# A change to a kernel

A Trainium2 kernel in Tile for eight cores. Each change is traced through the code before it is run; then its result is given, and at the end why.

## The inputs

From the reference program:

~~~python
D_MODEL = 1024
BATCH = 1
SEQ = 256
DEPTH = 2
N_MIXERS = 2
N_A_LAYERS = (DEPTH + 1) // 2
N_B_LAYERS = DEPTH // 2
D_FF = ((8 * D_MODEL // 3 + 127) // 128) * 128
CHUNK = 128
A_DIM = 2 * D_MODEL
A_HEADS = 8
A_HEAD_DIM = A_DIM // A_HEADS
POOL_WINDOWS = (2, 4, 8, 16)
B_GROUPS = len(POOL_WINDOWS)
B_DIM = D_MODEL
B_GROUP_DIM = B_DIM // B_GROUPS
EPS = 1e-6
kernel_name = "hybrid_sgu_pool_macaron"
_first_inputs = setup_float32
_narrow_inputs = setup_float32
_drawn_inputs = setup_float32
def setup_float32(seed: int = 0) -> dict:
    key = jax.random.key(0)
    ks = jax.random.split(key, 16)
    f32 = jnp.float32
    nrm = lambda k, shape, fan_in: jax.random.normal(k, shape, f32) * (fan_in ** -0.5)
    gain = lambda k, shape: 1.0 + 0.02 * jax.random.normal(k, shape, f32)
    return {
        "x": jax.random.normal(ks[0], (BATCH, SEQ, D_MODEL), f32),
        "ffn_norm": gain(ks[1], (DEPTH, 2, D_MODEL)),
        "ffn_w_in": nrm(ks[2], (DEPTH, 2, D_MODEL, 2 * D_FF), D_MODEL),
        "ffn_w_out": nrm(ks[3], (DEPTH, 2, D_FF, D_MODEL), D_FF),
        "mix_norm": gain(ks[4], (DEPTH, D_MODEL)),
        "a_w_in": nrm(ks[5], (N_A_LAYERS, D_MODEL, 2 * A_DIM), D_MODEL),
        "a_v_norm": gain(ks[6], (N_A_LAYERS, A_DIM)),
        "a_w_s": nrm(ks[7], (N_A_LAYERS, A_HEADS, CHUNK, CHUNK), CHUNK),
        "a_b_s": 1.0 + 0.02 * jax.random.normal(ks[8], (N_A_LAYERS, A_HEADS, CHUNK), f32),
        "a_w_out": nrm(ks[9], (N_A_LAYERS, A_DIM, D_MODEL), A_DIM),
        "b_w_in": nrm(ks[10], (N_B_LAYERS, D_MODEL, B_DIM), D_MODEL),
        "b_w_grp": nrm(ks[11], (N_B_LAYERS, B_GROUPS, B_GROUP_DIM, B_GROUP_DIM), B_GROUP_DIM),
        "b_scale": gain(ks[12], (N_B_LAYERS, B_DIM)),
        "b_w_out": nrm(ks[13], (N_B_LAYERS, B_DIM, D_MODEL), B_DIM),
        "final_norm": gain(ks[14], (D_MODEL,)),
    }
def setup_float32(seed=0):
    import zlib
    import numpy as np
    out = dict(_first_inputs(seed))
    spreads = {}
    factors = {'ffn_norm': 3.848,
     'mix_norm': 3.021,
     'a_v_norm': 7.393,
     'a_b_s': 5.636,
     'b_scale': 5.43,
     'final_norm': 2.873}
    for name, (base, spread) in spreads.items():
        noise = np.random.default_rng([zlib.crc32(name.encode()), seed]).standard_normal(out[name].shape)
        drawn = base * np.exp(spread * noise) if base else spread * noise
        out[name] = __import__('jax').numpy.asarray(drawn.astype(out[name].dtype))
    for name, factor in factors.items():
        out[name] = (out[name] * factor).astype(out[name].dtype)
    return out
def setup_float32(seed=0):
    out = dict(_narrow_inputs(seed))
    wider = {'a_v_norm': 4.45, 'a_b_s': 4.11, 'b_scale': 5.43, 'final_norm': 3.24}
    for name, times in wider.items():
        mean = out[name].mean()
        out[name] = (mean + times * (out[name] - mean)).astype(out[name].dtype)
    return out
def setup_float32(seed=0):
    import zlib
    import numpy as np
    out = dict(_drawn_inputs(seed))
    spreads = {}
    factors = {}
    for name, (base, spread) in spreads.items():
        noise = np.random.default_rng([zlib.crc32(name.encode()), seed]).standard_normal(out[name].shape)
        drawn = base * np.exp(spread * noise) if base else spread * noise
        out[name] = __import__('jax').numpy.asarray(drawn.astype(out[name].dtype))
    for name, factor in factors.items():
        out[name] = (out[name] * factor).astype(out[name].dtype)
    return out
def setup_inputs():
    return {k: jnp.asarray(v).astype(jnp.bfloat16) for k, v in setup_float32(0).items()}
~~~

## The kernel

This version passes the check below.

~~~python
import numpy as np
import ml_dtypes
from concourse import bass, mybir
BF = mybir.dt.bfloat16
F32 = mybir.dt.float32
I32 = mybir.dt.int32
ALU = mybir.AluOpType
ACTF = mybir.ActivationFunctionType
EPS = 1e-6
FF = 2816
FS = FF // 8
KT = 8
TOK = 128
TS = 16
C0, C1, C2 = 1.87634851, -1.2516003, 0.37525261
MANUAL = True
def input_shard_spec():
    allx = ("core_a", "core_b", "hbm")
    return {
        "ffn_w_out": (None, None, allx, None),
        "a_v_norm": (None, allx),
        "a_w_s": (None, allx, None, None),
        "a_b_s": (None, allx, None),
        "a_w_out": (None, allx, None),
        "b_w_in": (None, None, allx),
        "b_w_grp": (None, ("core_a", "core_b"), "hbm", None),
        "b_scale": (None, ("core_a", "core_b")),
        "b_w_out": (None, ("core_a", "core_b"), None),
    }
def _tables():
    ident = np.eye(128, dtype=np.float32)
    mask = np.triu(np.ones((128, 128), np.float32))
    ones = np.full((128, 128), 1.0 / 1024.0, np.float32)
    common = np.concatenate([ident, mask, ones], axis=1)
    tok = np.arange(128) // 8
    sel = (tok[:, None] == tok[None, :]).astype(np.float32) / 1024.0
    exact = np.concatenate([ident, sel], axis=1)
    bands = np.zeros((8, 128, 3, 128), np.float32)
    s = np.arange(128)[:, None]
    t = np.arange(128)[None, :]
    for r in range(8):
        w = (2, 4, 8, 16)[r // 2]
        cnt = np.minimum(t + 1, w).astype(np.float32)
        inb = ((s <= t) & (s > t - w)).astype(np.float32)
        bands[r, :, 0] = inb / cnt - ident
        bands[r, :, 1] = inb / w - ident
        bands[r, :, 2] = ((s - 128) > (t - w)).astype(np.float32) / w
    return common.astype(ml_dtypes.bfloat16), exact, bands.reshape(8 * 128, 384).astype(ml_dtypes.bfloat16)
def kernel(tc, ins, outs):
    nc = tc.nc
    out = outs[0]
    common_np, exact_np, bands_np = _tables()
    common_d = nc.inline_tensor(common_np, name="k_common")
    exact_d = nc.inline_tensor(exact_np, name="k_exact")
    bands_d = nc.inline_tensor(bands_np, name="k_bands")
    nc.scalar.preload_act_table_set("gelu_apprx_tanh_and_others")
    pid = nc.sync.partition_id()
    from contextlib import ExitStack
    with ExitStack() as es:
        pool = es.enter_context(tc.sbuf_pool(name="w", bufs=1))
        rot = es.enter_context(tc.sbuf_pool(name="rot", bufs=2))
        psum = es.enter_context(tc.psum_pool(name="ps", bufs=1))
        def pt(shape, tag, dt=F32):
            n = int(np.prod(shape[1:]))
            bank = 512 if dt == F32 else 1024
            t = psum.tile([128, bank], dt, name=tag, tag=tag, bufs={"mm": 3, "o": 2, "red": 1, "st": 1, "warm": 1}[tag])
            v = t[0:shape[0], 0:n]
            return v if len(shape) == 2 else v.rearrange("p (a b) -> p a b", b=shape[2])
        one1 = pool.tile([128, 128], BF, name="one1")
        nc.gpsimd.memset(one1[:], 1.0)
        bsp = pool.tile([128, 128], BF, name="bsp")
        nc.gpsimd.memset(bsp[:], 0.0)
        onef = pool.tile([128, 128], F32, name="onef")
        nc.gpsimd.memset(onef[:], 1.0)
        xr = [pool.tile([128, 1024], BF, name=f"xr{h}") for h in range(2)]
        nc.sync.dma_start(out=xr[0][:], in_=ins["x"][0, 0:128, :])
        common = pool.tile([128, 384], BF, name="common")
        nc.sync.dma_start(out=common[:], in_=common_d[:, :])
        ident, mask, ones = common[:, 0:128], common[:, 128:256], common[:, 256:384]
        vrow = pool.tile([50, 128], BF, name="vrow")
        nc.sync.dma_start(out=vrow[0:32], in_=ins["ffn_norm"][:, :, :].flatten().rearrange("(a b) -> a b", b=128))
        nc.sync.dma_start(out=vrow[32:48], in_=ins["mix_norm"][:, :].flatten().rearrange("(a b) -> a b", b=128))
        nc.sync.dma_start(out=vrow[48:50], in_=ins["b_scale"][:, :].flatten().rearrange("(a b) -> a b", b=128))
        pending = []
        def load(dst, src):
            pending.append((dst, src))
        def pump(n, gate=True):
            for i in range(min(n, len(pending))):
                dst, src = pending.pop(0)
                if gate and i == 0:
                    first = dst
                    while len(first.shape) > 2:
                        first = first[:, 0]
                    nc.gpsimd.memset(first[0:1, 0:2], 0.0)
                nc.sync.dma_start(out=dst, in_=src)
        def load_ffn(i, n, split):
            wi = pool.tile([128, KT, 2, FS], BF, name=f"wi{i}{n}")
            src = ins["ffn_w_in"][i, n].rearrange("(k p) (g c) -> p k g c", p=128, g=2)
            for k0 in range(0, KT, split):
                for g in range(2):
                    load(wi[:, k0:k0 + split, g], src[:, k0:k0 + split, g, bass.ds(pid * FS, FS)])
            wo = pool.tile([128, 3, 1024], BF, name=f"wo{i}{n}")
            so = ins["ffn_w_out"][i, n]
            for k in range(2):
                load(wo[:, k], so[k * 128:(k + 1) * 128, :])
            load(wo[0:96, 2], so[256:352, :])
            return wi, wo
        W = {}
        W[0] = load_ffn(0, 0, 2)
        pump(8, gate=False)
        nc.sync.dma_start(out=xr[1][:], in_=ins["x"][0, 128:256, :])
        xo = pool.tile([32, 1024], BF, name="xo")
        for h in range(2):
            load(xo[h * TS:(h + 1) * TS], ins["x"][0, bass.ds(pid * TS + h * 128, TS), :])
        awi = pool.tile([128, KT, 2, 256], BF, name="awi")
        src = ins["a_w_in"][0].rearrange("(k p) (g c) -> p k g c", p=128, g=2)
        for g in (1, 0):
            for k0 in range(0, KT, 4):
                load(awi[:, k0:k0 + 4, g], src[:, k0:k0 + 4, g, bass.ds(pid * 256, 256)])
        pump(9, gate=False)
        vn = pool.tile([128, 256], BF, name="vn")
        load(vn[:], ins["a_v_norm"][0].partition_broadcast(128))
        wsr = pool.tile([128, 128], BF, name="wsr")
        load(wsr[:], ins["a_w_s"][0, 0])
        load(bsp[0:1], ins["a_b_s"][0])
        awo = pool.tile([128, 2, 1024], BF, name="awo")
        for k in range(2):
            load(awo[:, k], ins["a_w_out"][0, k * 128:(k + 1) * 128, :])
        bwg = pool.tile([128, 256], BF, name="bwg")
        load(bwg[:], ins["b_w_grp"][0, 0])
        bwo = pool.tile([128, 2, 1024], BF, name="bwo")
        for k in range(2):
            load(bwo[:, k], ins["b_w_out"][0, k * 128:(k + 1) * 128, :])
        W[2] = load_ffn(0, 1, 2)
        W[3] = load_ffn(1, 0, 2)
        bwi = pool.tile([128, KT, 128], BF, name="bwi")
        for k0 in range(0, KT, 4):
            load(bwi[:, k0:k0 + 4], ins["b_w_in"][0, k0 * 128:(k0 + 4) * 128, :].rearrange("(k p) c -> p k c", p=128))
        band = pool.tile([128, 3, 128], BF, name="band")
        load(band[:].rearrange("p a b -> p (a b)"), bands_d[bass.ds(pid * 128, 128), :])
        exact = pool.tile([128, 256], F32, name="exact")
        load(exact[:], exact_d[:, :])
        identf, sel = exact[:, 0:128], exact[:, 128:256]
        W[5] = load_ffn(1, 1, 2)
        gfin = pool.tile([128, 128], BF, name="gfin")
        load(gfin[:], ins["final_norm"][:].rearrange("(k p) -> k p", p=128).unsqueeze(0).to_broadcast([TS, 8, 128]))
        DEFER = (2, 3, 5)
        rs = [pool.tile([128, 8, 128], BF, name=f"rs{i}") for i in range(12)]
        ag = [pool.tile([128, 8, 128], BF, name=f"ag{i}") for i in range(12)]
        sq_recv = [pool.tile([128, 8, 1], F32, name=f"sqr{i}") for i in range(2)]
        rcol = {(L, h): pool.tile([128, 1], F32, name=f"rc{L}{h}") for L in (1, 4) for h in range(2)}
        rbs = {(L, h): pool.tile([128, 8, TS], F32, name=f"rb{L}{h}") for L in DEFER for h in range(2)}
        cc = es.enter_context(tc.collective(
            replica_groups=[list(range(8))],
            shared_outs=[t[:] for t in rs + ag + sq_recv + list(rbs.values()) + list(rcol.values())],
            sems=36,
        ))
        sems = list(cc.sems)
        es.enter_context(tc.manual_schedule())
        def gather(dst, src, sem, pattern="R p f -> S p R f"):
            n = cc.remote_dma_broadcast_einops(dst, src, remote_sem=sem, repeat=pattern)
            cc.wait_inc(sem, n, acquire=[dst])
        def col_chain(p, scale, parts, done):
            m, y, b, c, d = (rot.tile([parts, 1], F32, name=f"cc{i}", tag=f"cc{i}_{parts}", bufs=3) for i in range(5))
            v = nc.vector
            return [
                lambda: v.tensor_scalar(m[:], p, scale, EPS, ALU.mult, ALU.add),
                lambda: v.tensor_scalar(y[:].bitcast(I32), m[:].bitcast(I32), -0.5, float(0x5F3759DF), ALU.mult, ALU.add),
                lambda: v.scalar_tensor_tensor(b[:], y[:], m[:], y[:], ALU.mult, ALU.mult),
                lambda: v.tensor_scalar(c[:], b[:], C2, C1, ALU.mult, ALU.add),
                lambda: v.tensor_scalar(d[:], c[:], b[:], C0, ALU.mult, ALU.add),
                lambda: done(d[:], y[:]),
            ]
        def times(dst, src):
            return lambda d, y: nc.vector.tensor_scalar(dst, src, d, y, ALU.mult, ALU.mult)
        def run(*lists):
            lists = [list(l) for l in lists]
            while any(lists):
                for l in lists:
                    if l:
                        l.pop(0)()
        def chain(p, eps_scale, shape, out_fn):
            m, y, a, b, c, d = (rot.tile(shape, F32, name=f"ch{i}", tag=f"ch{i}_{shape[1]}") for i in range(6))
            v = nc.vector
            return [
                lambda: v.tensor_scalar(m[:], p, eps_scale, EPS, ALU.mult, ALU.add),
                lambda: v.tensor_scalar(y[:].bitcast(I32), m[:].bitcast(I32), -0.5, float(0x5F3759DF), ALU.mult, ALU.add),
                lambda: v.tensor_tensor(a[:], y[:], y[:], ALU.mult),
                lambda: v.tensor_tensor(b[:], a[:], m[:], ALU.mult),
                lambda: v.tensor_scalar(c[:], b[:], C2, C1, ALU.mult, ALU.add),
                lambda: v.tensor_tensor(d[:], c[:], b[:], ALU.mult),
                lambda: out_fn(y, d),
            ]
        pw = pt([128, 128], "warm")
        def warm(n):
            for _ in range(n):
                nc.tensor.matmul(pw, one1[:], one1[:], start=True, stop=True)
        warm(24)
        psv = pt([128, 50], "st", BF)
        nc.tensor.transpose(psv, vrow[:], ident[0:50, 0:50])
        vec = pool.tile([128, 50], F32, name="vec")
        nc.vector.tensor_copy(vec[:], psv)
        def gvec(i):
            return vec[:, i * 8:(i + 1) * 8]
        GAIN = {0: gvec(0), 2: gvec(1), 3: gvec(2), 5: gvec(3), 1: gvec(4), 4: gvec(5)}
        hT, rb, st = {}, {}, {}
        xres = [None, None]
        def stream_in(h):
            t = pool.tile([128, 8, 128], BF, name=f"h0{h}")
            junk = rot.tile([128, 1024], BF, name="junk", tag="junk")
            ss = rot.tile([128, 1], F32, name="ss", tag="ss")
            for lo, hi, tag in ((0, 3, "o"), (3, 6, "o"), (6, 8, "red")):
                ps = pt([128, hi - lo, 128], tag, BF)
                for k in range(lo, hi):
                    nc.tensor.transpose(ps[:, k - lo], xr[h][:, k * 128:(k + 1) * 128], ident)
                if hi < 8:
                    nc.vector.tensor_tensor(t[:, lo:hi], ps, GAIN[0][:, lo:hi].unsqueeze(2).to_broadcast([128, hi - lo, 128]), ALU.mult)
                else:
                    for k in range(lo, hi):
                        nc.scalar.activation(t[:, k], ps[:, k - lo], ACTF.Copy, scale=GAIN[0][:, k:k + 1])
            nc.scalar.activation(junk[:], xr[h][:], ACTF.Square, accum_out=ss[:])
            st[f"ss{h}"] = ss
            hT[0, h] = lambda k: t[:, k]
        def row_rstd(key, col, diag_now=True):
            diag = rot.tile([128, 128], F32, name="diag", tag="diag")
            def mm():
                p = pt([128, 128], "st")
                nc.tensor.matmul(p, onef[:], diag[:], start=True, stop=True)
                r = pool.tile([128, 128], F32, name=f"rbd{key[0]}{key[1]}")
                nc.scalar.copy(r[:], p)
                rb[key] = r[:]
            if col is None:
                return times(diag[:], ident), mm
            nc.vector.tensor_scalar(diag[:], ident, col, None, ALU.mult)
            return mm
        def stream_rstd(h):
            done, mm = row_rstd((0, h), None)
            return col_chain(st[f"ss{h}"][:], 1.0 / 1024.0, 128, done), mm
        def own_rows():
            pso = pt([128, 8, 32], "red", BF)
            for k in range(KT):
                nc.tensor.transpose(pso[:, k], xo[:, k * 128:(k + 1) * 128], ident[0:32, 0:32])
            for h in range(2):
                t = rot.tile([128, TS, 8], F32, name=f"xres{h}", tag=f"xres{h}", bufs=2)
                nc.vector.tensor_copy(t[:].rearrange("p t k -> p k t"), pso[:, :, h * TS:(h + 1) * TS])
                xres[h] = t
        def prep_spatial():
            psw = pt([128, 128], "red", BF)
            nc.tensor.transpose(psw, wsr[:], ident)
            wsT = pool.tile([128, 128], BF, name="wsT")
            nc.vector.tensor_tensor(wsT[:], psw, mask, ALU.mult)
            st["wsT"] = wsT
        def prep_pool_weights():
            psg = pt([128, 2, 128], "red", BF)
            for k in range(2):
                nc.tensor.transpose(psg[:, k], bwg[:, k * 128:(k + 1) * 128], ident)
            gT = pool.tile([128, 2, 128], BF, name="gT")
            for k in range(2):
                nc.vector.tensor_scalar(gT[:, k], psg[:, k], vec[:, 48 + k:49 + k], None, ALU.mult)
            w2 = pool.tile([128, 1024], BF, name="w2")
            for b in range(2):
                po = pt([128, 512], "mm")
                for k in range(2):
                    nc.tensor.matmul(po, gT[:, k], bwo[:, k, b * 512:(b + 1) * 512], start=k == 0, stop=k == 1)
                nc.scalar.copy(w2[:, b * 512:(b + 1) * 512], po)
            st["w2"] = w2
        def out_parts(idx, n_k, lhs, rhs):
            box = {}
            def head(k):
                if "p" not in box:
                    box["p"] = [pt([128, 4, TOK], "o") for _ in range(2)]
                for mt in range(8):
                    nc.tensor.matmul(box["p"][mt // 4][:, mt % 4], lhs(k, mt), rhs(k), start=k == 0 and mt % 4 == 0, stop=False)
            def last(b):
                if "p" not in box:
                    box["p"] = [pt([128, 4, TOK], "o") for _ in range(2)]
                if b == 0:
                    box["send"] = rot.tile([128, 8, TS, 8], BF, name="send", tag="send")
                k = n_k - 1
                p, send = box["p"][b], box["send"]
                for m in range(4):
                    nc.tensor.matmul(p[:, m], lhs(k, b * 4 + m), rhs(k), start=k == 0 and m == 0, stop=m == 3)
                sv = send[:].rearrange("p s t m -> p m (s t)")[:, b * 4:b * 4 + 4]
                if b == 0:
                    nc.vector.tensor_copy(sv, p)
                else:
                    nc.scalar.copy(sv, p)
                    n = cc.remote_dma_broadcast_einops(
                        rs[idx][:], send[:].rearrange("p s t m -> p s (t m)"), remote_sem=sems[2 * idx],
                        rearrange="R p S f -> S p R f")
                    cc.wait_inc(sems[2 * idx], n, acquire=[rs[idx][:]])
                    pump(3)
            return head, last
        def hand_over(L, h):
            t = ag[2 * L + h]
            hT[L + 1, h] = lambda k: t[:].rearrange("p r (t k) -> p (r t) k", k=8)[:, :, k]
        def red(L, h, sq_act=True):
            if L == 5:
                return red_final(h)
            idx = 2 * L + h
            p = pt([128, TS, 8], "red")
            for r in range(8):
                nc.tensor.matmul(p.rearrange("p t k -> p (t k)"), ident, rs[idx][:, r], start=r == 0, stop=r == 7)
            xn = rot.tile([128, TS, 8], F32, name=f"xres{h}", tag=f"xres{h}", bufs=2)
            scale = 1.0 if L in (1, 4) else 0.25
            nc.vector.scalar_tensor_tensor(xn[:], p, scale, xres[h][:], ALU.mult, ALU.add)
            xres[h] = xn
            gain = GAIN[L + 1].unsqueeze(1).to_broadcast([128, TS, 8])
            sq = rot.tile([128, TS, 8], BF, name="sq", tag="sq")
            if sq_act:
                nc.scalar.activation(sq[:], xn[:], ACTF.Square)
            hs = rot.tile([128, TS, 8], BF, name="hs", tag="hs")
            nc.vector.tensor_tensor(hs[:], xn[:], gain, ALU.mult)
            gather(ag[idx][:], hs[:].rearrange("p t k -> p (t k)"), sems[2 * idx + 1])
            hand_over(L, h)
            pump(2)
            if not sq_act:
                nc.vector.tensor_tensor(sq[:], xn[:], xn[:], ALU.mult)
            if L == 4:
                pf = pt([128, 128], "red")
                nc.tensor.transpose(pf, xn[:].rearrange("p t k -> p (t k)"), identf)
                xf = pool.tile([128, 128], F32, name=f"xf{h}")
                nc.scalar.copy(xf[:], pf)
                st[f"xf{h}"] = xf
            def stat_row():
                p = pt([128, TS], "st")
                for k in range(KT):
                    nc.tensor.matmul(p, ones, sq[:, :, k], start=k == 0, stop=k == KT - 1)
                def spread(y, d):
                    r = rot.tile([128, TS], F32, name="rown", tag="rown")
                    nc.vector.scalar_tensor_tensor(r[:], d[:], C0, y[:], ALU.add, ALU.mult)
                    t = rbs[L + 1, h]
                    gather(t[:], r[:], sems[26 + 2 * DEFER.index(L + 1) + h])
                    rb[L + 1, h] = t[:].rearrange("p r t -> p (r t)")
                return chain(p, 1.0, [128, TS], spread)
            def stat_col():
                p = pt([TS, 1], "st")
                for k in range(KT):
                    nc.tensor.matmul(p, sq[:, :, k], ones[:, 0:1], start=k == 0, stop=k == KT - 1)
                def spread(d, y):
                    r = rot.tile([TS, 1], F32, name="rcown", tag="rcown")
                    nc.vector.tensor_tensor(r[:], d, y, ALU.mult)
                    gather(rcol[L + 1, h][:], r[:], sems[32 + 2 * (1, 4).index(L + 1) + h], "R t f -> S (R t) f")
                return col_chain(p, 1.0, TS, spread)
            return stat_row if (L + 1) in DEFER else stat_col
        def red_final(h):
            p = pt([128, 128], "red")
            for r in range(8):
                nc.tensor.matmul(p, rs[10 + h][:, r], ident, start=r == 0, stop=r == 7)
            xn = rot.tile([128, 128], F32, name="xnf", tag="xnf")
            nc.vector.scalar_tensor_tensor(xn[:], p, 0.25, st[f"xf{h}"][:], ALU.mult, ALU.add)
            junk = rot.tile([128, 128], F32, name="junkf", tag="junkf")
            q = rot.tile([128, 1], F32, name="qf", tag="qf")
            nc.scalar.activation(junk[:], xn[:], ACTF.Square, accum_out=q[:])
            xg = rot.tile([128, 128], F32, name="xgf", tag="xgf")
            nc.gpsimd.tensor_tensor(xg[:], xn[:], gfin[:], ALU.mult)
            def stat_mm():
                p = pt([128, 1], "st")
                nc.tensor.matmul(p, sel, q[:], start=True, stop=True)
                def finish(d, y):
                    o = rot.tile([128, 128], BF, name="of", tag="of")
                    nc.vector.tensor_scalar(o[:], xg[:], d, y, ALU.mult, ALU.mult)
                    gather(ag[10 + h][:], o[:], sems[2 * (10 + h) + 1])
                    nc.sync.dma_start(
                        out=out[0, h * 128:(h + 1) * 128, :].rearrange("(r t) (k p) -> (t k) r p", t=TS, p=128), in_=ag[10 + h][:])
                return col_chain(p, 1.0, 128, finish)
            return stat_mm
        def ffn_step(L, h, prev):
            wi, wo = W[L]
            hk = hT[L, h]
            acts = [None] * 3
            ms = [128, 128, 96]
            box, zs = {}, {}
            def z(j):
                m = ms[j]
                r = rb[L, h][0:m].unsqueeze(1).to_broadcast([m, 2, TOK])
                zt = rot.tile([128, 2, TOK], F32, name="z", tag="z", bufs=4)
                nc.vector.tensor_tensor(zt[0:m], box[j][0:m], r, ALU.mult)
                s = rot.tile([128, TOK], F32, name="silu", tag="silu", bufs=4)
                nc.scalar.activation(s[0:m], zt[0:m, 0], ACTF.Tanh, scale=0.5)
                zs[j] = zt, s
            def s1(j):
                m = ms[j]
                zt, s = zs[j]
                nc.vector.scalar_tensor_tensor(s[0:m], s[0:m], 1.0, zt[0:m, 0], ALU.add, ALU.mult)
            def s2(j):
                m = ms[j]
                zt, s = zs[j]
                a = rot.tile([128, TOK], BF, name="act", tag="act", bufs=6)
                nc.vector.tensor_tensor(a[0:m], s[0:m], zt[0:m, 1], ALU.mult)
                acts[j] = a
            def grp(j, g):
                m = ms[j]
                if g == 0:
                    box[j] = pt([128, 2, TOK], "mm")
                p = box[j]
                for k in range(KT):
                    nc.tensor.matmul(p[0:m, g], wi[:, k, g, j * 128:j * 128 + m], hk(k), start=g == 0 and k == 0, stop=g == 1 and k == KT - 1)
            def all_k():
                for j in range(3):
                    box[j] = pt([128, 2, TOK], "mm")
                for k in range(KT):
                    if k == 7:
                        rstd_mm[0]()
                    for g in range(2):
                        for j in range(3):
                            m = ms[j]
                            nc.tensor.matmul(box[j][0:m, g], wi[:, k, g, j * 128:j * 128 + m], hk(k), start=g == 0 and k == 0, stop=g == 1 and k == KT - 1)
            second = out_parts(2 * L + h, 3, lambda k, mt: wo[0:ms[k], k, mt * 128:(mt + 1) * 128], lambda k: acts[k][0:ms[k]])
            if (L, h) == (0, 0):
                all_k()
                z(0), z(1)
                yield
                s1(0), s2(0), z(2), s1(1), s2(1), s1(2), s2(2)
                yield
                second[0](0)
                second[0](1)
                second[1](0)
                second[1](1)
                return
            if (L, h) == (0, 1):
                grp(0, 0), grp(0, 1)
                rstd_mm[1]()
                z(0), s1(0), s2(0)
                yield
                grp(1, 0), grp(1, 1)
                z(1), s1(1), s2(1)
                grp(2, 0), grp(2, 1)
                z(2)
                second[0](0)
                stat = red(0, 0)
                second[0](1)
                s1(2), s2(2)
                run(stat())
                second[1](0)
                second[1](1)
                return
            stat = ops = None
            grp(0, 0)
            grp(0, 1)
            z(0)
            grp(1, 0)
            s1(0), s2(0)
            grp(1, 1)
            z(1)
            grp(2, 0)
            stat = red(*prev)
            grp(2, 1)
            z(2)
            s1(1), s2(1)
            second[0](0)
            ops = stat()
            second[0](1)
            for f in ops[:2]:
                f()
            s1(2)
            for f in ops[2:3]:
                f()
            s2(2)
            for f in ops[3:]:
                f()
            second[1](0)
            second[1](1)
            yield
        def sgu_parts(h):
            hk = hT[1, h]
            box = {}
            def v():
                box["v"] = p = pt([128, 256], "mm")
                for k in range(KT):
                    nc.tensor.matmul(p, hk(k), awi[:, k, 1], start=k == 0, stop=k == KT - 1)
            def v_act():
                gv = rot.tile([128, 256], F32, name="gv", tag="gv")
                nc.scalar.activation(gv[:], box["v"], ACTF.Gelu_apprx_tanh, scale=rcol[1, h][:])
                junk = rot.tile([128, 256], F32, name="junkv", tag="junkv")
                ss = rot.tile([128, 1], F32, name="ssv", tag="ssv")
                nc.scalar.activation(junk[:], gv[:], ACTF.Square, accum_out=ss[:])
                gather(sq_recv[h][:], ss[:], sems[24 + h])
                gg = rot.tile([128, 256], BF, name="gg", tag="gg")
                nc.gpsimd.tensor_tensor(gg[:], gv[:], vn[:], ALU.mult)
                box["gg"] = gg
            def u():
                box["u"] = p = pt([128, 2, TOK], "mm")
                for m in range(2):
                    for k in range(KT):
                        nc.tensor.matmul(p[:, m], awi[:, k, 0, m * 128:(m + 1) * 128], hk(k), start=m == 0 and k == 0, stop=m == 1 and k == KT - 1)
            def u_act():
                z = rot.tile([128, 2, TOK], F32, name="uz", tag="uz")
                nc.vector.tensor_tensor(z[:], box["u"], rb[1, h].unsqueeze(1).to_broadcast([128, 2, TOK]), ALU.mult)
                uT = rot.tile([128, 2, TOK], F32, name="uT", tag="uT")
                nc.scalar.activation(uT[:], z[:], ACTF.Gelu_apprx_tanh)
                box["uT"] = uT
            def gate_chain():
                s1 = rot.tile([128, 1], F32, name="s1", tag="s1")
                box["wr"] = wr = rot.tile([128, 128], BF, name="wr", tag="wr")
                return [lambda: nc.vector.reduce_sum(s1[:], sq_recv[h][:, :, 0], axis=mybir.AxisListType.X)] + col_chain(
                    s1[:], 1.0 / 2048.0, 128, times(wr[:], st["wsT"][:]))
            def gate_bias():
                box["g"] = p = pt([128, 2, TOK], "mm")
                for m in range(2):
                    nc.tensor.matmul(p[:, m], one1[:], bsp[:], start=m == 0, stop=False)
            def gate():
                p = box["g"]
                a = rot.tile([128, 2, TOK], BF, name="acta", tag="acta")
                for m in range(2):
                    nc.tensor.matmul(p[:, m], box["gg"][:, m * 128:(m + 1) * 128], box["wr"][:], start=False, stop=m == 1)
                nc.vector.tensor_tensor(a[:], box["uT"][:], p, ALU.mult)
                box["a"] = a
            head, last = out_parts(
                2 + h, 2, lambda k, mt: awo[:, k, mt * 128:(mt + 1) * 128], lambda k: box["a"][:, k])
            def second():
                head(0)
                last(0)
                last(1)
            return v, v_act, u, u_act, gate_chain, gate_bias, gate, second
        def sgu_layer():
            v, v_act, u, u_act, gate_chain, gate_bias, gate, second = sgu_parts(0)
            v()
            stat = red(0, 1, sq_act=False)
            mm = row_rstd((1, 0), rcol[1, 0][:])
            v_act()
            u()
            ops = stat()
            mm()
            gate_bias()
            run(ops[:-1])
            ops[-1]()
            u_act()
            gates = gate_chain()
            v1, v_act1, u1, u_act1, gate_chain1, gate_bias1, gate1, second1 = sgu_parts(1)
            run(gates)
            v1()
            gate()
            second()
            pump(3)
            mm = row_rstd((1, 1), rcol[1, 1][:])
            v_act1()
            u1()
            mm()
            u_act1()
            prep_pool_weights()
            run(gate_chain1())
            stat = red(1, 0)
            gate_bias1()
            gate1()
            ops = stat()
            second1()
            run(ops)
        def pool_parts(h):
            hk = hT[4, h]
            box = {}
            def pm():
                box["p"] = p = pt([128, 128], "mm")
                for k in range(KT):
                    nc.tensor.matmul(p, hk(k), bwi[:, k], start=k == 0, stop=k == KT - 1)
            def scaled():
                pS = pool.tile([128, 128], BF, name=f"pS{h}")
                nc.vector.tensor_scalar(pS[:], box["p"], rcol[4, h][:], None, ALU.mult)
                st[f"pS{h}"] = pS
            def mix():
                p = pt([128, 128], "mm")
                if h == 0:
                    nc.tensor.matmul(p, st["pS0"][:], band[:, 0], start=True, stop=True)
                else:
                    nc.tensor.matmul(p, st["pS0"][:], band[:, 2], start=True, stop=False)
                    nc.tensor.matmul(p, st["pS1"][:], band[:, 1], start=False, stop=True)
                a = rot.tile([128, 128], BF, name="pmix", tag="pmix")
                nc.vector.tensor_copy(a[:], p)
                box["a"] = a
            head, last = out_parts(
                8 + h, 1, lambda k, mt: st["w2"][:, mt * 128:(mt + 1) * 128], lambda k: box["a"][:])
            return pm, scaled, mix, last
        def pool_layer():
            pm, scaled, mix, last = pool_parts(0)
            pm()
            stat = red(3, 1)
            scaled()
            ops = stat()
            mix()
            run(ops[:2])
            last(0)
            last(1)
            run(ops[2:])
            pm, scaled, mix, last = pool_parts(1)
            pm()
            stat = red(4, 0)
            scaled()
            mix()
            ops = stat()
            last(0)
            last(1)
            run(ops)
        rstd_mm = [None, None]
        stream_in(0)
        ops, rstd_mm[0] = stream_rstd(0)
        run(ops)
        first = ffn_step(0, 0, None)
        next(first)
        stream_in(1)
        next(first)
        ops, rstd_mm[1] = stream_rstd(1)
        run(ops)
        second = ffn_step(0, 1, (0, 0))
        next(second)
        for _ in first:
            pass
        own_rows()
        prep_spatial()
        for _ in second:
            pass
        sgu_layer()
        prev = (1, 1)
        for L in (2, 3):
            for h in range(2):
                for _ in ffn_step(L, h, prev):
                    pass
                prev = (L, h)
        pool_layer()
        prev = (4, 1)
        for h in range(2):
            for _ in ffn_step(5, h, prev):
                pass
            prev = (5, h)
        warm(24)
        run(red(*prev)())
~~~

## The check

Each version is built for the chip and then run in the instruction-level simulator with its race detector on. The run must end, and the outputs must be finite and agree with the reference within bounds. A version can fail by a data race, a semaphore race, a deadlock, NaN or inf, wrong values, a read of memory that it has not written, or a refusal by the build. The simulator fills memory that was never written with NaN and refuses most reads of bytes that still belong to an earlier tile. Tile gives a tile its slot at its first write; tiles of one tag take their slots in the order in which the code first writes them, while other ready work may be reordered; a deadlock over slots is found when the kernel is built.

## Change 1, to the kernel above

~~~diff
--- before.py
+++ after.py
@@ -53,8 +53,6 @@
     common_d = nc.inline_tensor(common_np, name="k_common")
     exact_d = nc.inline_tensor(exact_np, name="k_exact")
     bands_d = nc.inline_tensor(bands_np, name="k_bands")
-    nc.scalar.preload_act_table_set("gelu_apprx_tanh_and_others")
-    pid = nc.sync.partition_id()
     from contextlib import ExitStack
     with ExitStack() as es:
         pool = es.enter_context(tc.sbuf_pool(name="w", bufs=1))
@@ -75,12 +73,13 @@
         xr = [pool.tile([128, 1024], BF, name=f"xr{h}") for h in range(2)]
         nc.sync.dma_start(out=xr[0][:], in_=ins["x"][0, 0:128, :])
         common = pool.tile([128, 384], BF, name="common")
-        nc.sync.dma_start(out=common[:], in_=common_d[:, :])
+        nc.scalar.dma_start(out=common[:], in_=common_d[:, :])
         ident, mask, ones = common[:, 0:128], common[:, 128:256], common[:, 256:384]
-        vrow = pool.tile([50, 128], BF, name="vrow")
-        nc.sync.dma_start(out=vrow[0:32], in_=ins["ffn_norm"][:, :, :].flatten().rearrange("(a b) -> a b", b=128))
-        nc.sync.dma_start(out=vrow[32:48], in_=ins["mix_norm"][:, :].flatten().rearrange("(a b) -> a b", b=128))
-        nc.sync.dma_start(out=vrow[48:50], in_=ins["b_scale"][:, :].flatten().rearrange("(a b) -> a b", b=128))
+        vrow = pool.tile([32, 128], BF, name="vrow")
+        nc.scalar.dma_start(out=vrow[:], in_=ins["ffn_norm"][:, :, :].flatten().rearrange("(a b) -> a b", b=128))
+        nc.scalar.preload_act_table_set("gelu_apprx_tanh_and_others")
+        vrow2 = pool.tile([18, 128], BF, name="vrow2")
+        pid = nc.sync.partition_id()
         pending = []
         def load(dst, src):
             pending.append((dst, src))
@@ -107,8 +106,11 @@
             return wi, wo
         W = {}
         W[0] = load_ffn(0, 0, 2)
-        pump(8, gate=False)
-        nc.sync.dma_start(out=xr[1][:], in_=ins["x"][0, 128:256, :])
+        pump(5, gate=False)
+        nc.scalar.dma_start(out=xr[1][:], in_=ins["x"][0, 128:256, :])
+        pump(6, gate=False)
+        nc.scalar.dma_start(out=vrow2[0:16], in_=ins["mix_norm"][:, :].flatten().rearrange("(a b) -> a b", b=128))
+        nc.scalar.dma_start(out=vrow2[16:18], in_=ins["b_scale"][:, :].flatten().rearrange("(a b) -> a b", b=128))
         xo = pool.tile([32, 1024], BF, name="xo")
         for h in range(2):
             load(xo[h * TS:(h + 1) * TS], ins["x"][0, bass.ds(pid * TS + h * 128, TS), :])
@@ -117,7 +119,7 @@
         for g in (1, 0):
             for k0 in range(0, KT, 4):
                 load(awi[:, k0:k0 + 4, g], src[:, k0:k0 + 4, g, bass.ds(pid * 256, 256)])
-        pump(9, gate=False)
+        pump(6, gate=False)
         vn = pool.tile([128, 256], BF, name="vn")
         load(vn[:], ins["a_v_norm"][0].partition_broadcast(128))
         wsr = pool.tile([128, 128], BF, name="wsr")
@@ -146,19 +148,20 @@
         load(gfin[:], ins["final_norm"][:].rearrange("(k p) -> k p", p=128).unsqueeze(0).to_broadcast([TS, 8, 128]))
         DEFER = (2, 3, 5)
         rs = [pool.tile([128, 8, 128], BF, name=f"rs{i}") for i in range(12)]
-        ag = [pool.tile([128, 8, 128], BF, name=f"ag{i}") for i in range(12)]
+        ag = [pool.tile([128, 8, 128], BF, name=f"ag{i}") for i in range(10)]
+        fin = [pool.tile([64, 8, 256], BF, name=f"fin{h}") for h in range(2)]
         sq_recv = [pool.tile([128, 8, 1], F32, name=f"sqr{i}") for i in range(2)]
         rcol = {(L, h): pool.tile([128, 1], F32, name=f"rc{L}{h}") for L in (1, 4) for h in range(2)}
         rbs = {(L, h): pool.tile([128, 8, TS], F32, name=f"rb{L}{h}") for L in DEFER for h in range(2)}
         cc = es.enter_context(tc.collective(
             replica_groups=[list(range(8))],
-            shared_outs=[t[:] for t in rs + ag + sq_recv + list(rbs.values()) + list(rcol.values())],
+            shared_outs=[t[:] for t in rs + ag + fin + sq_recv + list(rbs.values()) + list(rcol.values())],
             sems=36,
         ))
         sems = list(cc.sems)
         es.enter_context(tc.manual_schedule())
-        def gather(dst, src, sem, pattern="R p f -> S p R f"):
-            n = cc.remote_dma_broadcast_einops(dst, src, remote_sem=sem, repeat=pattern)
+        def gather(dst, src, sem, pattern="R p f -> S p R f", sizes=None):
+            n = cc.remote_dma_broadcast_einops(dst, src, remote_sem=sem, repeat=pattern, sizes=sizes)
             cc.wait_inc(sem, n, acquire=[dst])
         def col_chain(p, scale, parts, done):
             m, y, b, c, d = (rot.tile([parts, 1], F32, name=f"cc{i}", tag=f"cc{i}_{parts}", bufs=3) for i in range(5))
@@ -196,10 +199,12 @@
             for _ in range(n):
                 nc.tensor.matmul(pw, one1[:], one1[:], start=True, stop=True)
         warm(24)
-        psv = pt([128, 50], "st", BF)
-        nc.tensor.transpose(psv, vrow[:], ident[0:50, 0:50])
         vec = pool.tile([128, 50], F32, name="vec")
-        nc.vector.tensor_copy(vec[:], psv)
+        def gains(lo, hi, src):
+            psv = pt([128, hi - lo], "st", BF)
+            nc.tensor.transpose(psv, src, ident[0:hi - lo, 0:hi - lo])
+            nc.vector.tensor_copy(vec[:, lo:hi], psv)
+        gains(0, 32, vrow[:])
         def gvec(i):
             return vec[:, i * 8:(i + 1) * 8]
         GAIN = {0: gvec(0), 2: gvec(1), 3: gvec(2), 5: gvec(3), 1: gvec(4), 4: gvec(5)}
@@ -290,13 +295,16 @@
                         rearrange="R p S f -> S p R f")
                     cc.wait_inc(sems[2 * idx], n, acquire=[rs[idx][:]])
                     pump(3)
+                    if idx == 11:
+                        nc.gpsimd.tensor_copy(fin[0][0:1, 0, 0:2], fin[0][0:1, 0, 0:2])
+                        store(0)
             return head, last
         def hand_over(L, h):
             t = ag[2 * L + h]
             hT[L + 1, h] = lambda k: t[:].rearrange("p r (t k) -> p (r t) k", k=8)[:, :, k]
-        def red(L, h, sq_act=True):
+        def red(L, h, sq_act=True, between=None):
             if L == 5:
-                return red_final(h)
+                return red_final(h, between)
             idx = 2 * L + h
             p = pt([128, TS, 8], "red")
             for r in range(8):
@@ -309,6 +317,8 @@
             sq = rot.tile([128, TS, 8], BF, name="sq", tag="sq")
             if sq_act:
                 nc.scalar.activation(sq[:], xn[:], ACTF.Square)
+            if between:
+                between()
             hs = rot.tile([128, TS, 8], BF, name="hs", tag="hs")
             nc.vector.tensor_tensor(hs[:], xn[:], gain, ALU.mult)
             gather(ag[idx][:], hs[:].rearrange("p t k -> p (t k)"), sems[2 * idx + 1])
@@ -343,12 +353,17 @@
                     gather(rcol[L + 1, h][:], r[:], sems[32 + 2 * (1, 4).index(L + 1) + h], "R t f -> S (R t) f")
                 return col_chain(p, 1.0, TS, spread)
             return stat_row if (L + 1) in DEFER else stat_col
-        def red_final(h):
+        def store(h):
+            nc.sync.dma_start(
+                out=out[0, h * 128:(h + 1) * 128, :].rearrange("(r t) (k p) -> (t k) r p", t=TS, p=256), in_=fin[h][:])
+        def red_final(h, between=None):
             p = pt([128, 128], "red")
             for r in range(8):
                 nc.tensor.matmul(p, rs[10 + h][:, r], ident, start=r == 0, stop=r == 7)
             xn = rot.tile([128, 128], F32, name="xnf", tag="xnf")
             nc.vector.scalar_tensor_tensor(xn[:], p, 0.25, st[f"xf{h}"][:], ALU.mult, ALU.add)
+            if between:
+                between()
             junk = rot.tile([128, 128], F32, name="junkf", tag="junkf")
             q = rot.tile([128, 1], F32, name="qf", tag="qf")
             nc.scalar.activation(junk[:], xn[:], ACTF.Square, accum_out=q[:])
@@ -357,12 +372,13 @@
             def stat_mm():
                 p = pt([128, 1], "st")
                 nc.tensor.matmul(p, sel, q[:], start=True, stop=True)
+                box = fin[h]
                 def finish(d, y):
                     o = rot.tile([128, 128], BF, name="of", tag="of")
                     nc.vector.tensor_scalar(o[:], xg[:], d, y, ALU.mult, ALU.mult)
-                    gather(ag[10 + h][:], o[:], sems[2 * (10 + h) + 1])
-                    nc.sync.dma_start(
-                        out=out[0, h * 128:(h + 1) * 128, :].rearrange("(r t) (k p) -> (t k) r p", t=TS, p=128), in_=ag[10 + h][:])
+                    gather(box[:], o[:], sems[2 * (10 + h) + 1], "R (t j) p -> S t R (j p)", {"j": 2})
+                    if h == 1:
+                        store(1)
                 return col_chain(p, 1.0, 128, finish)
             return stat_mm
         def ffn_step(L, h, prev):
@@ -389,17 +405,36 @@
                 a = rot.tile([128, TOK], BF, name="act", tag="act", bufs=6)
                 nc.vector.tensor_tensor(a[0:m], s[0:m], zt[0:m, 1], ALU.mult)
                 acts[j] = a
+            def zg2():
+                m = ms[2]
+                zt = rot.tile([128, TOK], F32, name="zg", tag="zg")
+                nc.vector.tensor_tensor(zt[0:m], box[2][0:m, 0], rb[L, h][0:m], ALU.mult)
+                s = rot.tile([128, TOK], F32, name="silu", tag="silu", bufs=4)
+                nc.scalar.activation(s[0:m], zt[0:m], ACTF.Tanh, scale=0.5)
+                zs[2] = zt[:].unsqueeze(1), s
+            def sr2():
+                m = ms[2]
+                s = zs[2][1]
+                nc.vector.tensor_tensor(s[0:m], s[0:m], rb[L, h][0:m], ALU.mult)
+            def a2():
+                m = ms[2]
+                a = rot.tile([128, TOK], BF, name="act", tag="act", bufs=6)
+                nc.vector.tensor_tensor(a[0:m], zs[2][1][0:m], box[2][0:m, 1], ALU.mult)
+                acts[2] = a
             def grp(j, g):
                 m = ms[j]
                 if g == 0:
                     box[j] = pt([128, 2, TOK], "mm")
                 p = box[j]
                 for k in range(KT):
-                    nc.tensor.matmul(p[0:m, g], wi[:, k, g, j * 128:j * 128 + m], hk(k), start=g == 0 and k == 0, stop=g == 1 and k == KT - 1)
+                    nc.tensor.matmul(p[0:m, g], wi[:, k, g, j * 128:j * 128 + m], hk(k), start=k == 0, stop=k == KT - 1)
             def all_k():
                 for j in range(3):
                     box[j] = pt([128, 2, TOK], "mm")
                 for k in range(KT):
+                    if k == 4:
+                        stream_in(1)
+                        stream_rstd_start(1)
                     if k == 7:
                         rstd_mm[0]()
                     for g in range(2):
@@ -409,9 +444,7 @@
             second = out_parts(2 * L + h, 3, lambda k, mt: wo[0:ms[k], k, mt * 128:(mt + 1) * 128], lambda k: acts[k][0:ms[k]])
             if (L, h) == (0, 0):
                 all_k()
-                z(0), z(1)
-                yield
-                s1(0), s2(0), z(2), s1(1), s2(1), s1(2), s2(2)
+                z(0), z(1), s1(0), z(2), s2(0), s1(1), s1(2), s2(1), s2(2)
                 yield
                 second[0](0)
                 second[0](1)
@@ -420,22 +453,24 @@
                 return
             if (L, h) == (0, 1):
                 grp(0, 0), grp(0, 1)
+                yield
                 rstd_mm[1]()
-                z(0), s1(0), s2(0)
-                yield
+                z(0)
                 grp(1, 0), grp(1, 1)
-                z(1), s1(1), s2(1)
-                grp(2, 0), grp(2, 1)
-                z(2)
+                z(1), s1(0), s2(0)
+                grp(2, 0)
+                zg2()
+                grp(2, 1)
+                s1(1), s1(2), sr2(), s2(1), a2()
                 second[0](0)
                 stat = red(0, 0)
                 second[0](1)
-                s1(2), s2(2)
-                run(stat())
+                ops = stat()
+                run(ops[:2])
                 second[1](0)
                 second[1](1)
+                run(ops[2:])
                 return
-            stat = ops = None
             grp(0, 0)
             grp(0, 1)
             z(0)
@@ -444,23 +479,20 @@
             grp(1, 1)
             z(1)
             grp(2, 0)
-            stat = red(*prev)
+            zg2()
+            stat = red(*prev, between=lambda: s1(1))
+            s1(2), s2(1), sr2()
             grp(2, 1)
-            z(2)
-            s1(1), s2(1)
+            a2()
             second[0](0)
             ops = stat()
             second[0](1)
-            for f in ops[:2]:
-                f()
-            s1(2)
-            for f in ops[2:3]:
-                f()
-            s2(2)
-            for f in ops[3:]:
-                f()
+            n = 3 if len(ops) == 7 else 2
+            run(ops[:n])
             second[1](0)
+            run(ops[n:-2])
             second[1](1)
+            run(ops[-2:])
             yield
         def sgu_parts(h):
             hk = hT[1, h]
@@ -476,9 +508,12 @@
                 ss = rot.tile([128, 1], F32, name="ssv", tag="ssv")
                 nc.scalar.activation(junk[:], gv[:], ACTF.Square, accum_out=ss[:])
                 gather(sq_recv[h][:], ss[:], sems[24 + h])
-                gg = rot.tile([128, 256], BF, name="gg", tag="gg")
-                nc.gpsimd.tensor_tensor(gg[:], gv[:], vn[:], ALU.mult)
-                box["gg"] = gg
+                box["gv"] = gv
+            def gg():
+                g = rot.tile([128, 256], BF, name="gg", tag="gg")
+                nc.vector.tensor_tensor(g[:], box["gv"][:], vn[:], ALU.mult)
+                box["gg"] = g
+            v.gg = gg
             def u():
                 box["u"] = p = pt([128, 2, TOK], "mm")
                 for m in range(2):
@@ -516,36 +551,36 @@
         def sgu_layer():
             v, v_act, u, u_act, gate_chain, gate_bias, gate, second = sgu_parts(0)
             v()
-            stat = red(0, 1, sq_act=False)
             mm = row_rstd((1, 0), rcol[1, 0][:])
             v_act()
+            stat = red(0, 1, sq_act=False, between=v.gg)
             u()
             ops = stat()
             mm()
             gate_bias()
-            run(ops[:-1])
-            ops[-1]()
+            gates = gate_chain()
+            run(gates, ops)
             u_act()
-            gates = gate_chain()
             v1, v_act1, u1, u_act1, gate_chain1, gate_bias1, gate1, second1 = sgu_parts(1)
-            run(gates)
+            gate()
             v1()
-            gate()
             second()
             pump(3)
             mm = row_rstd((1, 1), rcol[1, 1][:])
             v_act1()
+            v1.gg()
             u1()
             mm()
             u_act1()
             prep_pool_weights()
+            gate_bias1()
             run(gate_chain1())
             stat = red(1, 0)
-            gate_bias1()
             gate1()
             ops = stat()
+            run(ops[:4])
             second1()
-            run(ops)
+            run(ops[4:])
         def pool_parts(h):
             hk = hT[4, h]
             box = {}
@@ -573,35 +608,33 @@
         def pool_layer():
             pm, scaled, mix, last = pool_parts(0)
             pm()
-            stat = red(3, 1)
             scaled()
-            ops = stat()
             mix()
-            run(ops[:2])
             last(0)
             last(1)
-            run(ops[2:])
+            stat = red(3, 1)
+            run(stat())
             pm, scaled, mix, last = pool_parts(1)
             pm()
             stat = red(4, 0)
             scaled()
             mix()
             ops = stat()
+            run(ops[:3])
             last(0)
             last(1)
+            run(ops[3:])
+        rstd_mm = [None, None]
+        def stream_rstd_start(h):
+            ops, rstd_mm[h] = stream_rstd(h)
             run(ops)
-        rstd_mm = [None, None]
         stream_in(0)
-        ops, rstd_mm[0] = stream_rstd(0)
-        run(ops)
+        stream_rstd_start(0)
         first = ffn_step(0, 0, None)
         next(first)
-        stream_in(1)
-        next(first)
-        ops, rstd_mm[1] = stream_rstd(1)
-        run(ops)
         second = ffn_step(0, 1, (0, 0))
         next(second)
+        gains(32, 50, vrow2[:])
         for _ in first:
             pass
         own_rows()
~~~

### Trace

1. The diff, in order.
 - Preload and `pid` move down; `common`, gains and `xr[1]` are loaded from the scalar queue.
 - `vrow` is cut into `vrow` [32,128] and `vrow2` [18,128].
 - Pumps 8 and 9 become 5, 6 and 6.
 - `ag` shrinks to 10; `fin[0..1]` [64,8,256] BF is added to `shared_outs`.
 - `gather` takes `sizes`.
 - `gains(lo, hi, src)` fills `vec` in two parts through tag "st".
 - `last(1)` with `idx == 11` gains a gpsimd copy on `fin[0]` and `store(0)`.
 - `red` and `red_final` take `between`; `finish` gathers into `fin[h]` and stores only for h 1.
 - `zg2`, `sr2`, `a2` are added; `grp` starts and stops per g; `all_k` calls `stream_in(1)` at k 4.
 - The `ffn_step`, `sgu_layer`, `pool_layer` and main orders are rewritten.

2. Load counts. `W[0]` queues 4 x 2 + 2 + 1 = 11 pairs, and 5 + 6 = 11 issues them all. Then `xo` gives 2 and `awi` 4, issued by 6. The old 8 + 9 = 17 is the same total, so the first gated pump finds the same queue head. `band` is now read by `mix` before the two pumps of `red(3, 1)`. After the ffn steps of layers 2 and 3, 5 pumps each: `W[2]` is issued by the five pump calls of the sgu layer, 2+3+3+2+3 = 13, leaving 9 of `W[3]`. Steps (2,0), (2,1) issue 10, and (3,0) issues `bwi`, `band`, `exact`. `band` therefore has its load before the pool layer.

3. Gains. `GAIN[0]` uses columns 0 to 8, written by `gains(0, 32, vrow[:])`. Columns 32 to 50 come from `gains(32, 50, vrow2[:])`, run after the first `next(second)`. Their first readers are `GAIN[1]` in `red(0, 0)`, after that yield, `vec[:, 48 + k...]` in `prep_pool_weights`, and `GAIN[4]` in `red(3, 0)`. All follow the write. Rows 0:16 and 16:18 of `vrow2` are both loaded. Closed.

4. Does `start=k == 0` on g 1 spoil g 0 in the same bank? `grp(j, 0)` has finished its eight matmuls when `grp(j, 1)` starts. By the Trainium skill's PSUM page, the first matmul of a group clears written-bits over the bank and leaves data alone, so g 0 keeps its values. `all_k`, where the two groups interleave, keeps the old `start=g == 0 and k == 0`. No loss there.

5. `zg2` reads `box[2][0:m, 0]` on Vector while `grp(2, 1)` next writes the same bank. Both name one PSUM tile, so Tile's bank tracking orders them. The algebra: `s1(2)` gives (tanh+1)·zg through the `unsqueeze(1)` view, `sr2` multiplies by rstd, `a2` multiplies by raw u. That equals the earlier product. In both callers `s1(2)`, `sr2`, `a2` come in that order.

6. `all_k` at k 4: `stream_in(1)` takes tags "o" and "red" while three "mm" buffers are held, and its transposes touch other banks. `rstd_mm[1]` and `hT[0, 1]` are set before `second` is created. The list `rstd_mm` exists before `next(first)`. Nothing is missing.

7. Sgu and pool. `rcol[1, 0]` is gathered by `run(ops[2:])` of step (0, 1), before `row_rstd((1, 0), ...)`. `v.gg` reads `box["gv"]`, set in `v_act`, called just before. `run(gates, ops)` uses tags `cc*_128` and `cc*_16`, three slots each. In the pool, `hT[4, 1]` is set by `red(3, 1)` before `pool_parts(1)`. These hold.

8. Layout of the final gather: "R (t j) p -> S t R (j p)" with j 2 takes 128 partitions to 64 rows of 256. The `store` view has t 16, p 256, k 4, so (t k) is 64. Shapes agree, and row 16-token major order matches partition t·8+k.

9. Now the chain split in `ffn_step`: `n = 3 if len(ops) == 7 else 2`, `run(ops[:n])`, `second[1](0)`, `run(ops[n:-2])`, `second[1](1)`, `run(ops[-2:])`. First trip (2, 0), prev (1, 1): a row chain of 7, so 3, then 2, then 2. The final op gathers `rbs[2, 1]`, whose reader is step (2, 1), later. Middle trip (5, 0), prev (4, 1): again 7, with `rbs[5, 1]` read in (5, 1).

10. Last trip (5, 1), prev (5, 0): `red` returns `red_final(0)`, whose `stat_mm` returns a `col_chain` of 6. So n is 2: ops m and y run, then `second[1](0)`, then b and c, then `second[1](1)`, then d and `done`. `done` is `finish`, holding `gather(box[:], ...)` with `box = fin[0]`.

11. Is `fin[0]` filled when `store(0)` is issued? The store sits in `last(1)` under `if idx == 11:`, and idx is 2·5 + 1 = 11, so it runs inside `second[1](1)`. That precedes `run(ops[-2:])`. In the written order the lines are: send of `rs[11]`, `nc.gpsimd.tensor_copy(fin[0][0:1, 0, 0:2], fin[0][0:1, 0, 0:2])`, `store(0)`, then d, then the gather into `fin[0]` with its `acquire=[dst]`.

12. Could an earlier line write `fin[0]`? The names touching it are the tile call, `shared_outs`, the copy, `store` and `finish`. No memset exists. The wait for sems[21] is placed by `wait_inc` in `gather`, after the store, so it cannot hold the copy or the store. `manual_schedule` is in force and dependencies follow the written order, so a later write becomes a write-after-read, not a source.

13. Consequence: the copy reads two elements of partition 0 that nothing has written, and `store(0)` reads all 64 x 8 x 256 elements and puts them in output rows 0 to 127. Another core's broadcast into `fin[0]` is also unordered with these reads, a possible race, but the local order fails on every schedule. `fin[1]` is sound: `store(1)` follows its gather.

14. Weighing: the start flags, gains, pumps and PSUM sharing close. The certain fault is the read of `fin[0]` ahead of its gather, forecast as a read of never-written memory; the unordered remote write and NaN in the output stand behind it.

Verdict before the run: it reads memory that it has not written, or goes out of bounds (chance of passing: 4 in 100).

### Result

The version read memory that it had not written, or went out of bounds.

~~~text
concourse.bass_interp.WorkerFailure: Worker process crashed during simulation: 1 (exit code 1), 2 (exit code 1), 3 (exit code 1), 4 (exit code 1), 5 (exit code 1), 6 (exit code 1), 7 (exit code 1), 8 (exit code 1)
Worker 1 raised RuntimeError: Attempt to read data for sbuf tensor fin0_181 (id: 55) accessed memory that's uninitialized
(The other workers' errors are in this exception's `raised`, and on stderr.)
~~~

## Trying a fix

Step 11 holds the fault, and steps 12 and 13 confirm it: `fin0_181` is `fin[0]`, read uninitialized on workers 1 to 8. `finish` must be emitted before `second[1](1)`; only the trip whose `prev` is (5, 0) needs this, so the split at -2 moves there alone.

~~~diff
--- before.py
+++ after.py
@@ -491,7 +491,8 @@
             run(ops[:n])
             second[1](0)
-            run(ops[n:-2])
+            cut = len(ops) if prev[0] == 5 else len(ops) - 2
+            run(ops[n:cut])
             second[1](1)
-            run(ops[-2:])
+            run(ops[cut:])
             yield
         def sgu_parts(h):
~~~

With `cut` at 6 in step (5, 1), the gather into `fin[0]` and its `acquire` precede the copy and `store(0)`, so both wait for sems[21]; every core sends that gather before its copy waits, so no cycle arises. Other trips keep their order, and no tile is added. The remaining risk is what the crash hid: the `(t j) p` regrouping of partitions in the final broadcast, or a race in the reordered layers. Passing is likely. Chance of passing: 88 in 100.

The patched version passed the check.

The run confirms the cure in simulation; the patched version was not run on a chip. Before `store(0)` the gather is now written, so the acquire covers the read. It gives up the placing of the last two closures after `second[1](1)` in step (5, 1) alone. The try's "read uninitialized on workers 1 to 8" goes too far: eight workers crashed, but the printed uninitialized read is Worker 1's.

## Why change 1 failed

`cc.wait_inc(sem, n, acquire=[dst])` declares the count and holds this core's later reads and writes of `dst`; this is settled from the tools' source. An access written ahead of it is not held. The kernel before the change stored inside `finish`, right after its gather, so its store was covered.

A chip would be harmed (not run): this core's own share comes after the store in the written order and nothing makes the store wait for it, so output rows 0 to 127 can get bytes the gather has not delivered.

The trace in hindsight. The forecast was right; steps 10 to 12 decided it. One slip is in step 2: "(3, 0) issues `bwi`, `band`, `exact`". After 9 loads of `W[3]`, the tenth load of steps (2, 0) and (2, 1) is the first half of `bwi`; step (3, 0) issues the second half, then `band`, `exact` and two loads of `W[5]`. The conclusion about `band` stands. Step 12 is loose where it says that `wait_inc` places a wait: the call executes nothing itself, and later accesses of `fin[0]` wait for the count; its conclusion stands too. The possible race of step 13, a peer's broadcast against these early reads, is absent from the patched version, where the acquire precedes them. The pass settles in simulation the two risks that the try named: the `(t j) p` regrouping of the final broadcast and a race in the reordered layers.

To carry over. When a read of a gathered buffer, or the gather itself, is moved, check for every trip that the gather, with its acquire, is written before the read. Where the gather sits in a sliced list of closures, run the slices with the actual list length of that trip.
